# A change to a kernel

A Trainium2 kernel in raw Bass. Each change is traced through the code before it is run; then its result is given, and at the end why.

## The inputs

From the reference program:

~~~python
D_MODEL = 2048
BATCH = 1
SEQ = 256
DEPTH = 1
DEC_BATCH = 8
DEC_SEQ = 4
PAST_LEN = 256
PAGE_SIZE = 128
D_MIX = D_MODEL
CONV_CH = D_MIX // 2
CONV_W = 31
N_HEADS = 8
HEAD_DIM = (D_MIX - CONV_CH) // N_HEADS
ATT_W = N_HEADS * HEAD_DIM
ROT_DIM = HEAD_DIM // 4
ROPE_THETA = 500000.0
WINDOWS = (128, 512, 2048)
DILATIONS = (1, 4, 16)
Q_BLOCK = 128
WIN_MAX = max(WINDOWS)
ATT_SCALE = HEAD_DIM ** -0.5
IN_COLS = 2 * CONV_CH + 3 * ATT_W
N_ADA = 6
PEER_HEADS = 8
PEER_NKEYS = 128
PEER_DK = 128
PEER_TOPK = 16
N_EXPERTS = PEER_NKEYS * PEER_NKEYS
TOK_BLOCK = 128
EPS = 1e-6
kernel_name = 'hymba_conformer_dilated_peer_decode_step'
_drawn_inputs = setup_inputs
def setup_inputs(seed: int = 0) -> dict:
    key = jax.random.key(seed)
    ks = jax.random.split(key, 24)
    def nrm(k, shape, scale):
        return jax.random.normal(k, shape, jnp.float32) * scale
    lw = min(WIN_MAX, PAST_LEN)
    return {
        'x_prompt': nrm(ks[0], (BATCH, SEQ, D_MODEL), 1.0),
        'x_sample': nrm(ks[1], (DEC_BATCH, DEC_SEQ, D_MODEL), 1.0),
        'cache_k': nrm(ks[2], (DEPTH, DEC_BATCH, lw, N_HEADS, HEAD_DIM), 1.0),
        'cache_v': nrm(ks[3], (DEPTH, DEC_BATCH, lw, N_HEADS, HEAD_DIM), 1.0),
        'state_conv': nrm(ks[4], (DEPTH, DEC_BATCH, CONV_W - 1, CONV_CH), 0.5),
        'c_prompt': nrm(ks[5], (BATCH, D_MODEL), 1.0),
        'c_sample': nrm(ks[6], (DEC_BATCH, D_MODEL), 1.0),
        'w_ada': nrm(ks[7], (DEPTH, D_MODEL, N_ADA * D_MODEL), 0.1 * D_MODEL ** -0.5),
        'b_ada': nrm(ks[8], (DEPTH, N_ADA * D_MODEL), 0.01),
        'norm1_g': 1.0 + nrm(ks[9], (DEPTH, D_MODEL), 0.02),
        'w_in': nrm(ks[10], (DEPTH, D_MODEL, IN_COLS), D_MODEL ** -0.5),
        'conv_w': nrm(ks[11], (DEPTH, CONV_W, CONV_CH), CONV_W ** -0.5),
        'conv_b': nrm(ks[12], (DEPTH, CONV_CH), 0.01),
        'conv_ln_g': 1.0 + nrm(ks[13], (DEPTH, CONV_CH), 0.02),
        'conv_ln_b': nrm(ks[14], (DEPTH, CONV_CH), 0.01),
        'attn_out_g': 1.0 + nrm(ks[15], (DEPTH, N_HEADS, HEAD_DIM), 0.02),
        'w_out': nrm(ks[16], (DEPTH, D_MIX, D_MODEL), D_MIX ** -0.5),
        'norm2_g': 1.0 + nrm(ks[17], (DEPTH, D_MODEL), 0.02),
        'peer_wq': nrm(ks[18], (DEPTH, D_MODEL, PEER_HEADS * 2 * PEER_DK), D_MODEL ** -0.5),
        'peer_keys': nrm(ks[19], (DEPTH, PEER_HEADS, 2, PEER_NKEYS, PEER_DK), PEER_DK ** -0.5),
        'peer_u': nrm(ks[20], (DEPTH, N_EXPERTS, D_MODEL), D_MODEL ** -0.5),
        'peer_v': nrm(ks[21], (DEPTH, N_EXPERTS, D_MODEL), PEER_HEADS ** -0.5),
        'final_g': 1.0 + nrm(ks[22], (D_MODEL,), 0.02),
    }
def setup_inputs(seed=0):
    import zlib
    import numpy as np
    out = dict(_drawn_inputs(seed))
    spreads = {}
    factors = {'conv_b': 3.907,
     'conv_ln_g': 25.892,
     'conv_ln_b': 52.957,
     'final_g': 22.194,
     'attn_out_g': 18.397,
     'norm2_g': 14.639}
    for name, (base, spread) in spreads.items():
        noise = np.random.default_rng([zlib.crc32(name.encode()), seed]).standard_normal(out[name].shape)
        drawn = base * np.exp(spread * noise) if base else spread * noise
        out[name] = jnp.asarray(drawn.astype(out[name].dtype))
    for name, factor in factors.items():
        out[name] = (out[name] * factor).astype(out[name].dtype)
    return out
~~~

## The kernel

This version passes the check below. Parts that the changes do not touch are left out, as marked.

~~~python
from contextlib import ExitStack
import concourse.bass as bass
from concourse import mybir
F32 = mybir.dt.float32
F32R = mybir.dt.float32r
BF16 = mybir.dt.bfloat16
U32 = mybir.dt.uint32
ALU = mybir.AluOpType
ACT = mybir.ActivationFunctionType
AX_X = mybir.AxisListType.X
P = 128
D = 2048
KC = D // P
SEQ = 256
DB, DS = 8, 4
TS = DB * DS
T = SEQ + TS
NC = 1 + DB
# ... lines 19 to 21 left out
CT = 8
# ... lines 23 to 27 left out
H = 8
# ... lines 29 to 47 left out
UNIT = 1024
# ... lines 49 to 51 left out
ADA_FIRST = 8
ADA_MID = 8
ADA_MIXER = 4
ADA_BEFORE = ADA_FIRST + ADA_MID
ADA_LAST = ADA_TILES - ADA_BEFORE - ADA_MIXER
MID_QUAD = 2
Q_GLU = 0
Q_QKV = Q_GLU + CT
Q_OUT = Q_QKV + 12
Q_WQ = Q_OUT + KC // 2
Q_PEER = Q_WQ + KC // 2
CW = 32
# ... lines 64 to 80 left out
JOBS = [(0, 0), (0, 1), (1, 0), (2, 0), (3, 0), (1, 1), (4, 0), (5, 0), (6, 0), (7, 0)]
# ... lines 82 to 87 left out
V_LNG, V_LNB, V_CB, V_AG = 48, 56, 64, 72
V_CW = 80
V_ADA = V_CW + CT * CONV_W
V_N = V_ADA + N_ADA * KC
# ... lines 92 to 97 left out
def layer_kernel(nc, xT_d, cT_d, glu0_d, w_ada_d, w_in_d, w_out_d, w_q_d, keys_d, u_d, v_d, u_rows, v_rows, ck_d, cv_d,
# ... lines 99 to 112 left out
    hi = [sb(f"hi{s}", [P, UNIT], F32R) for s in range(4)]
    lo = [sb(f"lo{s}", [P, UNIT], F32R) for s in range(4)]
# ... lines 115 to 117 left out
    act_hi, act_lo = act_hl[:, :, 0, :], act_hl[:, :, 1, :]
    x_at = base[0]
    xT = sb("xT", [P, KC, T])
    mods_at = base[0]
    mods = sb("mods", [P, N_ADA * KC, NC])
    vecs = sb("vecs", [P, V_N])
# ... lines 124 to 128 left out
    m_g2 = sb("m_g2", [P, KC, NC])
    m_g5 = sb("m_g5", [P, KC, NC])
    tmp_s = sb("tmp_s", [P, 2, TS])
# ... lines 132 to 141 left out
    conv_y = at("conv_y", [P, CT, T], F32, zone + 17920)
# ... lines 143 to 155 left out
    head_inv = at("head_inv", [H, T], F32, zone + 27136)
    head_rows = at("head_rows", [H, H, P], F32, zone + 67072)
# ... lines 158 to 162 left out
    oT = qkvT[:, 2 * H:3 * H, :]
# ... lines 164 to 223 left out
    with ExitStack() as ctx:
        def sem(name):
            return ctx.enter_context(nc.semaphore(name))
        zb = ctx.enter_context(nc.psum_tensor("zb", [P, 4, 512], F32))
        vb = ctx.enter_context(nc.psum_tensor("vb", [P, 4, 512], F32))
# ... lines 229 to 233 left out
        lo_ready = sem("lo_ready")
        unit_used = sem("unit_used")
        z_free = sem("z_free")
# ... lines 237 to 249 left out
        row_turned = sem("row_turned")
        mods_ready = sem("mods_ready")
# ... lines 252 to 256 left out
        h_hi = sem("h_hi")
        h_half = sem("h_half")
        h_split = sem("h_split")
# ... lines 260 to 298 left out
        inv_spread = sem("inv_spread")
        o_normed = sem("o_normed")
        x1_step = sem("x1_step")
        x1_tile = sem("x1_tile")
# ... lines 303 to 354 left out
        def load(sp, q, s, dst_src):
            sp.wait_ge(lo_ready, 4 * q + s + 1)
            if isinstance(q, int) and q in tiles_before:
                sp.wait_ge(ada_used, 8 * tiles_before[q] - 8 + s + 1)
            if isinstance(q, int) and q == Q_PEER:
                sp.wait_ge(ahead_used, s + 1)
            sp.dma_start(raw[s][:, :] if dst_src[0] is None else dst_src[0], dst_src[1]).then_inc(raw_in[s], 16)
        def split_hi(act, q, s):
            act.wait_ge(raw_in[s], 16 * q + 16)
            act.wait_ge(unit_used, 4 * q + s + 1)
            if isinstance(q, int) and q in tiles_before:
                act.wait_ge(ada_used, 8 * tiles_before[q] - 4 + s + 1)
            if isinstance(q, int) and q == Q_PEER:
                act.wait_ge(ahead_used, 2 * AHEAD - 8 + s + 1)
            act.activation(hi[s][:, :], raw[s][:, :], ACT.Copy).then_inc(hi_ready, 1)
        def split_lo(dve, q, s):
            dve.wait_ge(hi_ready, 4 * q + s + 1)
            if isinstance(q, int) and q == Q_PEER:
                dve.wait_ge(ahead_used, 2 * AHEAD - 4 + s + 1)
            if isinstance(q, int) and q == Q_OUT:
# ... lines 375 to 387 stand in the diff
                    w_h, w_l = hi[s][:, j * P:(j + 1) * P], lo[s][:, j * P:(j + 1) * P]
                    pe.matmul(zb[:, bank, 0:T], w_h, act_hi[:, k, :], start=(k == 0), stop=False)
                    pe.matmul(zb[:, bank, 0:T], w_h, act_lo[:, k, :], start=False, stop=False)
                    last = pe.matmul(zb[:, bank, 0:T], w_l, act_hi[:, k, :], start=False, stop=(k == KC - 1))
                last.then_inc(unit_used, 1)
        @block.sync
        def _(sp):
            def load_ada(slots, n, waits):
                for k in range(8):
                    if waits:
                        sp.wait_ge(ada_used, 8 * n - 8 + k + 1)
                    sp.dma_start(slots[k][:, :], w_ada_d[n, k]).then_inc(tile_here[k], 16)
            def load_ada_beside(n0, count, q):
                for k in range(8):
                    if k < 4:
                        sp.wait_ge(lo_ready, 4 * q + k + 1)
                    else:
                        sp.wait_ge(unit_used, 4 * q + k - 3)
# ... lines 406 to 418 stand in the diff
            with sp.Fori(1, ADA_FIRST - 1) as n:
                load_ada(ada_first, n, True)
            load_in(0)
            load_ada(ada_first, ADA_FIRST - 1, True)
            for j in range(CT + 12):
# ... lines 424 to 426 left out
                if 0 <= h < 2 * ADA_MID:
                    for k in range(4):
                        sp.wait_ge(ada_used, 8 * ADA_FIRST + (4 * h - 3 + k if h else 0))
                        u = 4 * (h % 2) + k
# ... lines 431 to 440 stand in the diff
                        sp.wait_ge(ada_used, 8 * n - 8 + k + 1)
                    sp.dma_start(ada_last[k][:, :], w_ada_d[n, k]).then_inc(tile_here[k], 16)
            load_proj(Q_WQ, KC // 2, w_q_d)
            for u in range(2 * AHEAD):
                k = ahead_slot(u)
                if u < 4:
                    sp.wait_ge(lo_ready, 4 * Q_PEER + u + 1)
                elif u < 12:
                    sp.wait_ge(unit_used, 4 * Q_PEER + u % 4 + 1)
                else:
                    sp.wait_ge(ahead_used, u - 7)
                sp.dma_start(ahead_in[k][:, :], u_d[u // 2][:, UNIT * (u % 2):UNIT * (u % 2 + 1)]) \
                    .then_inc(first_in[u] if u < 4 else tile_here[u % 8], 16)
            def load_u(q, i2):
                for s in range(4):
                    load(sp, q, s, (None, u_d[i2 + s // 2][:, UNIT * (s % 2):UNIT * (s % 2 + 1)]))
# ... lines 457 to 473 left out
        def _(pool):
            pool.memset(c_wide[:, :, :], 0.0).then_inc(zero_ready, 1)
            pool.wait_ge(x_in, 16)
            pool.tensor_tensor(sq[:, :, :], xT[:, :, :], xT[:, :, :], ALU.mult).then_inc(sq_ready, 1)
            pool.wait_ge(vecs_in, 16)
            pool.wait_ge(mods_ready, ADA_FIRST + 2)
            with pool.Fori(0, CT) as ct:
# ... lines 481 to 486 left out
                pool.tensor_tensor(out, window, taps, ALU.mult).then_inc(prod_step, 1)
# ... lines 488 to 493 left out
                pool.tensor_tensor(conv_y[:, bass.ds(ct, 1), SEQ:T].rearrange("p c t -> p t c"), prod[:, :, 0:1],
                                   prod[:, :, 1:2], ALU.add).then_inc(conv_s_done, 1)
                pool.wait_ge(conv_s_done, ct + 1)
            pool.wait_ge(z_half, CT)
            pool.dma_start(conv_out, glu[:, :, SEQ:GW]).then_inc(hist_out, 16)
# ... lines 499 to 506 left out
            pool.wait_ge(unit_used, 4 * Q_OUT + 4)
# ... lines 508 to 516 left out
            for n in range(4, 32):
                if n in (8, 16):
                    g = n // 16
                    if g:
                        pool.wait_ge(score_ready, JOBS.index((0, 1)) + 1)
# ... lines 522 to 525 left out
            pool.wait_ge(prob_ready, len(JOBS))
            pool.dma_start(keysT[:, :, :], keys_d).then_inc(keys_in, 16)
            pool.wait_ge(h_split, 3)
            pool.dma_start(spill_d, xT[:, :, :].rearrange("p k t -> p (k t)")).then_inc(spilled, 16)
# ... lines 530 to 585 left out
            pool.wait_ge(y_out, 16 * 4)
        @block.scalar
        def _(act):
# ... lines 589 to 594 stand in the diff
                act.activation(rs[:, :], total, ACT.Sqrt, bias=eps, scale=1.0 / n).then_inc(root_ready, 1)
            for dst, src, arrived in ((cT[:, :, :], cT_d, c_in), (xT[:, :, :], xT_d, x_in),
                                      (consts[:, :], consts_d, consts_in), (vecs[:, :], vecs_d, vecs_in)):
                act.dma_start(dst, src).then_inc(arrived, 16)
            act.sem_inc(z_free, 4)
            act.sem_inc(row_copied, 2)
            act.sem_inc(g_copied, 2)
            act.wait_ge(c_in, 16)
            act.wait_ge(zero_ready, 1)
            act.activation(c_wide[:, :, 0:NC], cT[:, :, :], ACT.Silu).then_inc(silu_done, 1)
            def ada_out(n, b):
                act.wait_ge(row_turned, n + 1)
                act.wait_ge(ada_used, 8 * n + 8)
                rows = zb[:, b, :] if small_bank(n) is zb else vb[:, 1 + b, :]
                act.activation(ada_row[b][:, :], rows, ACT.Copy).then_inc(row_copied, 1)
            def first_tile(n, b):
                ada_out(n, b)
            def normed_hi(c, done, scale, shift):
# ... lines 613 to 618 left out
                act.activation(act_hi[:, 4 * c:4 * c + 4, :], hF[:, 4 * c:4 * c + 4, :], ACT.Copy).then_inc(h_hi, 1)
# ... lines 620 to 633 left out
            quad_hi(Q_GLU)
            first_tile(ADA_FIRST - 1, 1)
# ... lines 636 to 638 left out
            act.wait_ge(mods_ready, ADA_FIRST + 2)
            def mid_row(j):
                h = j - MID_QUAD
                if 0 <= h < 2 * ADA_MID and h % 2:
# ... lines 643 to 649 stand in the diff
            for j in range(12):
                if j < 11:
                    quad_hi(Q_QKV + 1 + j)
                else:
                    act.wait_ge(unit_used, 4 * Q_OUT + 4)
                pair = zb[:, 2 * (j % 2):2 * (j % 2) + 2, 0:T]
                act.activation(qkvT[:, 2 * j:2 * j + 2, :], pair, ACT.Copy).then_inc(qkv_evac, 1)
                mid_row(CT + j)
            for g in range(6):
                n = TOK_TILES[g // 2][1]
                act.wait_ge(v_turned, g + 1)
                act.activation(v_tok[0:n, g // 2, 512 * (g % 2):512 * (g % 2) + 512], vb[0:n, g % 4, :], ACT.Copy) \
                    .then_inc(v_copied, 1)
            act.wait_ge(ln_centred, 1)
            act.activation(sq_ln[:, :, :], conv_y[:, :, :], ACT.Square).then_inc(ln_sq, 1)
# ... lines 665 to 674 left out
            def probs_out(n):
# ... lines 676 to 679 left out
                if sample:
# ... lines 681 to 683 left out
                    act.activation(pT[0:TS, 256:384], vb[0:TS, 2, 256:384], ACT.Copy).then_inc(pT_ready, 1)
                else:
                    act.activation(pT[:, :], vb[:, 2, 0:384], ACT.Copy).then_inc(pT_ready, 1)
            def attention_out(n):
                g, sample = JOBS[n]
                if sample:
                    act.wait_ge(o_rows, g + 1)
                    act.activation(o_row[:, :], vb[:, 3, 256:384], ACT.Copy).then_inc(o_rows_copied, 1)
                act.wait_ge(o_ready, n + 1)
                if sample:
                    act.activation(oT[:, 4 * g:4 * g + 4, SEQ:T],
                                   vb[:, 3, 256:384].rearrange("p (h t) -> p h t", h=4), ACT.Copy) \
                        .then_inc(o_copied, 1)
                else:
                    act.activation(oT[:, g, 0:SEQ], vb[:, 3, 0:256], ACT.Copy).then_inc(o_copied, 1)
            def ada_step(k):
                if k % 2:
                    ada_out(ADA_BEFORE + k // 2, k // 2 % 2)
            exps(0)
            root(zb[:, 1, 0:T], CT * P, ln_sqsum, 1)
            for n in range(len(JOBS)):
# ... lines 705 to 708 left out
                for k in ada[1:2]:
                    ada_step(k)
                if n + 1 < len(JOBS):
# ... lines 712 to 717 stand in the diff
                        last = act.activation(conv_y[:, ct, :], conv_y[:, ct, :], ACT.Silu,
                                              bias=vecs[:, V_LNB + ct:V_LNB + ct + 1],
                                              scale=vecs[:, V_LNG + ct:V_LNG + ct + 1])
                    last.then_inc(ln_out, 1)
                if n == SILU_JOBS + 1:
                    act.wait_ge(ln_out, SILU_JOBS)
                    act.activation(act_hi[:, 0:CT, :], conv_y[:, :, :], ACT.Copy).then_inc(h_hi, 1)
# ... lines 725 to 740 stand in the diff
                n, b = ADA_BEFORE + ADA_MIXER + k, k % 2
                act.wait_ge(row_turned, n + 3)
                for c in range(4):
                    last = act.activation(m_g5[:, 4 * k + c, :], vb[:, 3, 64 * b + NC * c:64 * b + NC * c + NC],
                                          ACT.Identity, bias=vecs[:, V_ADA + 4 * n + c:V_ADA + 4 * n + c + 1])
                last.then_inc(mods_ready, 1)
            for j in range(KC // 2):
                if j > 1 and j % 2:
                    last_mods(j // 2 - 1)
                if j < KC // 2 - 1:
                    split_hi(act, Q_OUT + 2 + j, 0)
                act.wait_ge(x1_tile, j + 2)
                act.activation(hF[:, 2 * j:2 * j + 2, :], xT[:, 2 * j:2 * j + 2, :], ACT.Square).then_inc(sq_ready, 1)
                if j < KC // 2 - 1:
                    for s in range(1, 4):
                        split_hi(act, Q_OUT + 2 + j, s)
# ... lines 757 to 762 left out
            act.wait_ge(h_split, 3)
            def score_copy(j):
# ... lines 765 to 767 left out
                act.activation(s_q[j % 2][:, :, :], vb[:, j % 2, :].rearrange("p (k d) -> p k d", k=4), ACT.Copy) \
                    .then_inc(s_copied, 1)
            for j in range(KC // 2):
                b = j % 2
                if j == 2:
                    act.wait_ge(spilled, 16)
                    act.wait_ge(hs_turned, 1)
                    for b2 in range(2):
                        act.activation(h_rows[b2][:, :, :], vb[:, 2 * b2:2 * b2 + 2, :], ACT.Copy).then_inc(hs_copied, 1)
                    for r in (0, NGT):
# ... lines 778 to 784 stand in the diff
                    last_mods(ADA_LAST - 1)
                act.activation(qpT[:, 2 * j:2 * j + 2, :], zb[:, 2 * b:2 * b + 2, 0:T], ACT.Copy).then_inc(qp_copied, 1)
                if j >= 2:
# ... lines 788 to 791 left out
            act.activation(s_s[:, :, :], vb[:, 3, :].rearrange("p (k d) -> p k d", k=4), ACT.Copy).then_inc(s_copied, 1)
# ... lines 793 to 796 left out
            def picks_out(tt):
                t0, n = TOK_TILES[tt]
                act.wait_ge(picks_turned, tt + 1)
                for c, dst in enumerate((i1T, i2T, gT)):
                    act.activation(dst[:, t0:t0 + n], zb[:, 2, c * P:c * P + n], ACT.Copy) \
                        .then_inc(picks_copied, 1)
            def ahead_out(i):
                act.wait_ge(ahead_used, 2 * i + 2)
                act.activation(gl_ahead[:, i, :], zb[:, i % 2, 0:ND], ACT.Gelu).then_inc(ahead_gelu, 1)
# ... lines 806 to 819 left out
            def gate_block(blk, b, first):
# ... lines 821 to 823 left out
                for k in range(4):
# ... lines 825 to 828 left out
                    act.activation(out, rows, ACT.Copy).then_inc(g_copied, 1)
# ... lines 830 to 839 left out
            def round_w(e, pp, par):
                out = w_first[par] if pp == 0 else w_rest[pp - 1]
                act.wait_ge(w_mid, e + 1)
                act.activation(out[:, :, 0, :], w_f[:, :, :], ACT.Copy).then_inc(w_hi_done, 1)
            def weigh_hi(g, pp, par):
# ... lines 845 to 848 left out
                act.activation(out[:, :, 0, :], w_f[:, :, :], ACT.Copy).then_inc(w_hi_done, 1)
            def keep_sums():
                act.activation(ys[:, :], vb[:, 2, :], ACT.Copy).then_inc(ys_copied, 1)
            def beside(n):
# ... lines 853 to 858 left out
                if n == token_unit(TS - 1) + 5:
                    act.wait_ge(ys_turned, 1)
                    act.activation(y_kept[:, :, :].rearrange("p k t -> p (k t)"), vb[:, 2, :], ACT.Copy).then_inc(ys_kept, 1)
# ... lines 862 to 908 left out
        def _(pe):
            pe.sem_inc(unit_used, 4)
            pe.sem_inc(row_turned, 2)
            pe.sem_inc(g_ready, 2)
# ... lines 913 to 933 left out
            def turn_row(n, b):
                pe.wait_ge(row_copied, n + 3)
                pe.wait_ge(mods_ready, n + 2)
                bank = small_bank(n)
                for c in range(4):
                    at_c = 64 * b + NC * c
                    last = pe.matmul(bank[:, 3, at_c:at_c + NC], ada_row[b][:, c * P:(c + 1) * P], sel,
# ... lines 941 to 948 left out
            pe.wait_ge(sq_ready, 1)
            channel_sum(vb[:, 2, 0:T], sq, KC, stat_ready)
            for n in range(1, ADA_FIRST):
# ... lines 952 to 962 stand in the diff
                if 2 <= h <= 2 * ADA_MID and h % 2 == 0:
                    turn_row(ADA_FIRST + h // 2 - 1, (h // 2 - 1) % 2)
            pe.wait_ge(masks_in, 16)
            pe.wait_ge(qkv_evac, KV_PAIRS)
            pe.wait_ge(mods_ready, ADA_BEFORE + 2)
# ... lines 968 to 975 left out
            for i in range(4):
                if i == 1:
                    pe.wait_ge(v_copied, 6)
                elif i >= 2:
# ... lines 980 to 1065 left out
            channel_sum(zb[:, 1, 0:T], sq_ln, CT, ln_sqsum)
            pe.wait_ge(root_ready, 2)
            for n in range(len(JOBS)):
                ada, more = ada_steps(n), n + 1 < len(JOBS)
# ... lines 1070 to 1078 left out
                mix_values(n, 0)
                for k in ada[2:3]:
                    ada_step(k)
                mix_values(n, 1)
# ... lines 1083 to 1100 stand in the diff
                pe.wait_ge(sq_ready, j + 2)
                for k in range(2):
                    done = pe.matmul(vb[:, 0, 0:T], ones, hF[:, bass.ds(2 * j + k, 1), :], start=(first and k == 0),
                                     stop=(last and k == 1))
# ... lines 1105 to 1120 stand in the diff
                    pe.wait_ge(s_copied, j - 1)
                for hp in range(2 * j, 2 * j + 2):
                    for tt in range(2):
                        at_hp = NK * (2 * tt + hp % 2)
                        pe.matmul(vb[:, j % 2, at_hp:at_hp + NK], qpT[:, hp, P * tt:P * tt + P], keysT[:, hp, :],
                                  start=True, stop=True)
# ... lines 1127 to 1135 stand in the diff
                for r in (0, NGT):
                    last = pe.matmul(vb[r:r + NGT, k // 4, P * (k % 4):P * (k % 4) + P], hF[:, k, ND:T], ident,
                                     start=True, stop=True)
            last.then_inc(hs_turned, 1)
            pe.wait_ge(keys_in, 16)
            q_pair(2)
# ... lines 1142 to 1144 left out
            for j in range(3, KC // 2):
                q_pair(j)
# ... lines 1147 to 1192 left out
            def u_quad(q, p, pp, n=None):
                for s in range(4):
# ... lines 1195 to 1197 left out
                    pe.wait_ge(lo_ready, 4 * q + s + 5)
                    for j in range(8):
                        k = 8 * (s % 2) + j
                        w_h, w_l = hi[s][:, j * P:(j + 1) * P], lo[s][:, j * P:(j + 1) * P]
# ... lines 1202 to 1206 left out
                    last.then_inc(unit_used, 1)
                    if n is not None:
                        beside(n + s)
            def v_unit(q, g, c, par):
                s, bank = c % 4, c % 2
                pe.wait_ge(vb_free, KC * g + c + 1)
                pe.wait_ge(lo_ready, 4 * q + s + 5)
# ... lines 1214 to 1221 left out
                last.then_inc(unit_used, 1)
# ... lines 1223 to 1280 left out
            for k in range(KC):
                if k % 4 == 0:
                    pe.wait_ge(sq_ready, KC // 2 + 2 + k // 4)
                last = pe.matmul(zb[:, 0, 0:T], ones, sq[:, k, :], start=(k == 0), stop=(k == KC - 1))
            last.then_inc(stat_ready, 1)
        @block.vector
        def _(dve):
# ... lines 1288 to 1290 left out
                return ins.then_inc(dve_step, 1)
            def settle():
                dve.wait_ge(dve_step, steps[0])
# ... lines 1294 to 1299 stand in the diff
                settle()
            def batches(ap):
                return ap[:, :, SEQ:T].rearrange("p k (b s) -> p k b s", b=DB)
            def normed_samples(c, scale, shift):
                h = batches(hF[:, 4 * c:4 * c + 4, :])
                mark(dve.tensor_tensor(h, h, scale[:, 4 * c:4 * c + 4, 1:NC].unsqueeze(3).to_broadcast([P, 4, DB, DS]),
                                       ALU.mult))
                settle()
                dve.tensor_tensor(h, h, shift[:, :, 1:NC].unsqueeze(3).to_broadcast([P, 4, DB, DS]), ALU.add) \
                    .then_inc(h_ready, 1)
            def normed_lo(c, done, hi_done):
                dve.wait_ge(h_ready, done + c + 1)
                dve.wait_ge(h_hi, hi_done + c + 1)
                last = part_lo(4 * c, 4 * c + 4, hF[:, 4 * c:4 * c + 4, :])
                if c % 2:
                    last.then_inc((h_half, h_split)[c // 2], 1)
            def part_lo(k0, k1, src):
                return dve.tensor_tensor(act_lo[:, k0:k1, :], src, act_hi[:, k0:k1, :].bitcast(F32), ALU.subtract)
            dve.sem_inc(lo_ready, 4)
            dve.sem_inc(mods_ready, 2)
            dve.sem_inc(glu_ready, 1)
            dve.sem_inc(rope_done, 1)
            dve.sem_inc(vb_free, 2)
            dve.sem_inc(z_sum, 2)
            dve.sem_inc(x1_tile, 1)
            dve.wait_ge(vecs_in, 16)
            def take_mods(n, b):
                dve.wait_ge(row_turned, n + 3)
                dve.tensor_tensor(mods[:, bass.ds(4 * n, 4), :],
                                  small_bank(n)[:, 3, 64 * b:64 * b + 4 * NC].rearrange("p (c r) -> p c r", c=4),
                                  vecs[:, bass.ds(V_ADA + 4 * n, 4)].unsqueeze(2).to_broadcast([P, 4, NC]),
                                  ALU.add).then_inc(mods_ready, 1)
# ... lines 1332 to 1334 left out
            def first_norm(c):
                ks = slice(4 * c, 4 * c + 4)
                dve.wait_ge(mods_ready, 2 * c + 4)
# ... lines 1338 to 1370 left out
            def mid_mods(j):
                h = j - MID_QUAD - 1
                if 2 <= h <= 2 * ADA_MID and h % 2 == 0:
                    take_mods(ADA_FIRST + h // 2 - 1, (h // 2 - 1) % 2)
            dve.wait_ge(glu0_in, 16)
            taps = [(ct, w, len(turn)) for turn in CONV_TURNS for w in range(CONV_W) for ct in turn]
            def convolve(n0, n1):
                for n in range(n0, n1):
                    ct, w, turn = taps[n]
                    out = conv_y[:, ct, 0:SEQ]
                    window = glu[:, ct, w:w + SEQ]
                    tap = vecs[:, V_CW + CONV_W * ct + w:V_CW + CONV_W * ct + w + 1]
                    if w == 0:
                        dve.tensor_scalar(out, window, tap, vecs[:, V_CB + ct:V_CB + ct + 1], ALU.mult, ALU.add) \
                            .then_inc(conv_step, 1)
                    else:
                        dve.wait_ge(conv_step, n - turn + 1)
                        dve.scalar_tensor_tensor(out, window, tap, out, ALU.mult, ALU.add).then_inc(conv_step, 1)
# ... lines 1389 to 1395 stand in the diff
                                  sig[:, 0:SEQ].unsqueeze(1), ALU.mult).then_inc(z_half, 1)
                new = row[:, :, GW_P:GW].rearrange("p c (b w) -> p (c b) w", b=DB)[:, :, HIST:GW_S]
                dve.tensor_tensor(new, zb[:, 2 * b, SEQ:T].rearrange("p (b s) -> p b s", b=DB),
                                  sig[:, SEQ:T].rearrange("p (b s) -> p b s", b=DB), ALU.mult) \
                    .then_inc(glu_ready, 1)
                dve.wait_ge(glu_ready, j + 2)
                dve.sem_inc(z_free, 2)
# ... lines 1403 to 1405 left out
            first = CONV_IN_GLU * (CT - 3)
            for j in range(12):
                mid_mods(CT + j)
                if j < 11:
                    quad_lo(Q_QKV + 1 + j)
                dve.wait_ge(qkv_evac, j + 1)
                dve.sem_inc(z_free, 2)
                convolve(first + (len(taps) - first) * j // 12, first + (len(taps) - first) * (j + 1) // 12)
            dve.wait_ge(conv_s_done, CT)
# ... lines 1415 to 1420 left out
            for i in range(4):
# ... lines 1422 to 1424 left out
                dve.tensor_tensor(r_t[:, :, :], (zb, vb)[i % 2][0:ROT, :, 0:T], sin, ALU.mult).then_inc(rope_step, 1)
                dve.tensor_tensor(rows, rows, cos, ALU.mult).then_inc(rope_step, 1)
                dve.wait_ge(rope_step, 2 * i + 2)
                dve.tensor_tensor(rows, rows, r_t[:, :, :], ALU.add).then_inc(rope_done, 1)
# ... lines 1429 to 1433 left out
            def front(n):
# ... lines 1435 to 1439 left out
                dve.scalar_tensor_tensor(sc[n % 2][:, 0:width], vb[:, n % 2, 0:width], SCALE,
                                         masks[:, neg:neg + width], ALU.mult, ALU.add).then_inc(masked, 1)
# ... lines 1442 to 1446 left out
            def back(n):
# ... lines 1448 to 1450 left out
                for c0, c1, c in JOB_COLS[sample]:
                    col = small[:, 6 * n + c + 2:6 * n + c + 3]
                    mark(dve.tensor_tensor_reduce(ex[n % 2][:, c0:c1], ex[n % 2][:, c0:c1],
                                                  masks[:, cnt + c0:cnt + c1], 1.0, 0.0, ALU.mult, ALU.add, col))
# ... lines 1455 to 1458 left out
                for c0, c1, c in JOB_COLS[sample]:
                    last = dve.tensor_scalar(ex[n % 2][:, c0:c1], ex[n % 2][:, c0:c1],
                                             small[:, 6 * n + c + 4:6 * n + c + 5], None, ALU.mult)
# ... lines 1462 to 1464 left out
            dve.tensor_tensor(conv_y[:, :, :], conv_y[:, :, :], over(rs[:, :], CT), ALU.mult).then_inc(ln_z, 1)
            def ada_step(k):
                if k and k % 2 == 0:
                    take_mods(ADA_BEFORE + k // 2 - 1, (k // 2 - 1) % 2)
            for n in range(len(JOBS)):
                ada = ada_steps(n)
# ... lines 1471 to 1476 stand in the diff
                    front(n + 1)
                for k in ada[2:4]:
# ... lines 1479 to 1520 stand in the diff
                ks = slice(4 * c, 4 * c + 4)
                mark(dve.tensor_tensor(hF[:, ks, :], xT[:, ks, :], over(rs[:, :], 4), ALU.mult))
# ... lines 1523 to 1530 stand in the diff
                settle()
                for r, row in rows:
                    dve.max_index(si_u[:, row, 0:8], sv[:, row, 0:8], src[:, r, :])
# ... lines 1534 to 1545 left out
            for j in range(KC // 2):
# ... lines 1547 to 1550 left out
                if j == 2:
                    for b2 in range(2):
                        dve.wait_ge(hs_copied, b2 + 1)
                        rest = h_rows[b2][NGT:ROWS, :, :]
# ... lines 1555 to 1561 stand in the diff
                best_keys(j)
            dve.wait_ge(s_copied, KC // 2 + 1)
            best_rows([(r, 32 + r) for r in range(4)], s_s, KC // 2)
            mark(dve.tensor_copy(io16[:, :], consts[:, K_IO16:K_IO16 + TOPK]))
            for tt, hn in enumerate(TOPK_HEADS):
# ... lines 1567 to 1569 left out
                mark(dve.tensor_tensor(cand[:, 0:hn, 0:16], first[:, :, 0:1].to_broadcast([P, hn, TOPK]), second, ALU.add))
                mark(dve.tensor_tensor(cand[:, 0:hn, 16:72].rearrange("n h (a b) -> n h a b", a=7),
                                       first[:, :, 1:8].unsqueeze(3).to_broadcast([P, hn, 7, 8]),
                                       second[:, :, 0:8].unsqueeze(2).to_broadcast([P, hn, 7, 8]), ALU.add))
                mark(dve.tensor_tensor(cand[:, 0:hn, 72:80], first[:, :, 8:16], second[:, :, 0:1].to_broadcast([P, hn, 8]),
                                       ALU.add))
# ... lines 1576 to 1630 left out
            dve.wait_ge(mods_ready, ADA_TILES + 2)
# ... lines 1632 to 1646 left out
            def add_halves(q, p, pp):
                b = pp % 2
                dve.wait_ge(unit_used, 4 * q + 8)
                halves = zb[:, 2 * b:2 * b + 2, 0:2 * ND].rearrange("p e (h t) -> p e t h", h=2)
                dve.tensor_reduce(zs[b][:, :, :], halves, AX_X, ALU.add).then_inc(z_sum, 1)
            def weigh(e, pp, par, gates_wait):
# ... lines 1653 to 1660 left out
                if pp == 0 and gates_wait is None:
# ... lines 1662 to 1665 left out
                dve.tensor_tensor(w_f[:, :, :].rearrange("p e (b t) -> p e b t", t=TB),
                                  values.rearrange("p e (b t) -> p e b t", t=TB), gates, ALU.mult).then_inc(w_mid, 1)
# ... lines 1668 to 1681 left out
            def column(t):
# ... lines 1683 to 1685 left out
                dve.tensor_scalar(w_col[t % 2][:, :], iota[:, 0:TS], consts[:, K_IOTA + t % TS:K_IOTA + t % TS + 1],
                                  w_s[:, t:t + 1], ALU.is_equal, ALU.mult).then_inc(w_col_ready, 1)
            def beside(n):
# ... lines 1689 to 1695 left out
                for i in batches_at(n, 6):
                    dve.wait_ge(hid_gelu, i + 1)
                    dve.tensor_tensor(w_s[:, 8 * i:8 * i + 8], hid_s[:, 8 * i:8 * i + 8],
                                      gT[:, ND + 8 * i:ND + 8 * i + 8], ALU.mult).then_inc(w_s_ready, 1)
# ... lines 1700 to 1718 left out
            def add_sums(q, g, c):
                dve.wait_ge(unit_used, 4 * q + c % 4 + 5)
                dve.tensor_tensor(acc[:, c, :, :], acc[:, c, :, :],
                                  vb[:, c % 2, 0:2 * ND].rearrange("p (h t) -> p h t", h=2), ALU.add).then_inc(vb_free, 1)
# ... lines 1723 to 1776 left out
            for c in range(KC):
# ... lines 1778 to 1780 left out
                dve.wait_ge(unit_used, 4 * q + c % 4 + 5)
# ... lines 1782 to 1788 left out
                if c % 4 == 3:
                    dve.wait_ge(vb_free, KC * (NG - 1) + c + 3)
                    dve.sem_inc(x2_ready, 1)
# ... lines 1792 to 1798 left out
def kernel(**a):
# ... lines 1800 to 1820 left out
    vecs = np.zeros((P, V_N), np.float32)
# ... lines 1822 to 1830 left out
    consts[:, K_SEL:K_SEL + NC] = np.tile(np.eye(CW, NC), (P // CW, 1))
# ... lines 1832 to 1877 left out
~~~

## The check

Each version is built for the chip and then run in the instruction-level simulator with its race detector on. The run must end, and the outputs must be finite and agree with the reference within bounds. A version can fail by a data race, a semaphore race, a deadlock, NaN or inf, wrong values, a read of memory that it has not written, or a refusal by the build. The simulator fills memory that was never written with NaN and refuses most reads of bytes that still belong to an earlier tile.

## Change 1, to the kernel above

~~~diff
--- before.py
+++ after.py
@@ -375,13 +375,25 @@
                 dve.wait_ge(cache_used, 25 + s)
             dve.tensor_tensor(lo[s][:, :], raw[s][:, :], hi[s][:, :].bitcast(F32), ALU.subtract) \
                 .then_inc(lo_ready, 1)
-        def project(pe, q, parity, tile=None, both_halves=None):
+        def open_unit(pe, q0, half, s, tile):
+            if half == 0:
+                pe.wait_ge(z_free, tile + s + 1)
+            pe.wait_ge(lo_ready, 4 * (q0 + half) + s + 5)
+            for j in range(8):
+                k = 8 * half + j
+                w_h, w_l = hi[s][:, j * P:(j + 1) * P], lo[s][:, j * P:(j + 1) * P]
+                pe.matmul(zb[:, s, 0:T], w_h, act_hi[:, k, :], start=(k == 0), stop=False)
+                pe.matmul(zb[:, s, 0:T], w_h, act_lo[:, k, :], start=False, stop=False)
+                last = pe.matmul(zb[:, s, 0:T], w_l, act_hi[:, k, :], start=False, stop=(k == KC - 1))
+            last.then_inc(unit_used, 1)
+        def open_quad(pe, q0, half, tile):
+            for s in range(4):
+                open_unit(pe, q0, half, s, tile)
+        def project(pe, q, parity, tile):
             for s in range(4):
                 bank = 2 * parity + s // 2
-                if s % 2 == 0 and tile is not None:
+                if s % 2 == 0:
                     pe.wait_ge(z_free, tile + s // 2 + 1)
-                if s % 2 and both_halves is not None:
-                    pe.wait_ge(h_split, both_halves)
                 pe.wait_ge(lo_ready, 4 * q + s + 5)
                 for j in range(8):
                     k = 8 * (s % 2) + j
@@ -406,13 +418,19 @@
                     sp.dma_start(ada_in[k][:, :], w_ada_d[n0, k]).then_inc(tile_here[k], 16)
                 with sp.Fori(1, count) as n:
                     load_ada(ada_in, n + n0, True)
+            def load_opening(q0, half, w_d):
+                for s in range(4):
+                    load(sp, q0 + half, s, (None, w_d[s][:, UNIT * half:UNIT * (half + 1)]))
             def load_proj(q0, count, w_d):
-                for s in range(4):
-                    load(sp, q0, s, (None, w_d[s // 2][:, UNIT * (s % 2):UNIT * (s % 2 + 1)]))
-                with sp.Fori(1, count) as j:
+                load_opening(q0, 0, w_d)
+                load_opening(q0, 1, w_d)
+                with sp.Fori(2, count) as j:
                     for s in range(4):
                         load(sp, q0 + j, s, (None, w_d[2 * j + s // 2][:, UNIT * (s % 2):UNIT * (s % 2 + 1)]))
             def load_in(j):
+                if j < 2:
+                    load_opening(Q_GLU, j, w_in_d)
+                    return
                 for s in range(4):
                     load(sp, Q_GLU + j, s, (None, w_in_d[2 * j + s // 2][:, UNIT * (s % 2):UNIT * (s % 2 + 1)]))
             load_ada(ada_first, 0, False)
@@ -431,10 +449,13 @@
                         sp.dma_start(ada_mid[k][:, :], w_ada_d[ADA_FIRST + h // 2, u]).then_inc(tile_here[u], 16)
             load_ada_beside(ADA_BEFORE, ADA_MIXER, Q_OUT)
             for j in range(KC // 2):
-                for s in range(4):
-                    load(sp, Q_OUT + j, s, (None, w_out_d[2 * j + s // 2][:, UNIT * (s % 2):UNIT * (s % 2 + 1)]))
+                if j < 2:
+                    load_opening(Q_OUT, j, w_out_d)
+                else:
+                    for s in range(4):
+                        load(sp, Q_OUT + j, s, (None, w_out_d[2 * j + s // 2][:, UNIT * (s % 2):UNIT * (s % 2 + 1)]))
                 if j == 0:
-                    sp.wait_ge(inv_spread, 1)
+                    sp.wait_ge(inv_spread, 2)
                 n = ADA_BEFORE + ADA_MIXER + j // 2
                 for k in range(4 * (j % 2), 4 * (j % 2) + 4):
                     if j >= 2:
@@ -589,6 +610,16 @@
             def quad_hi(q):
                 for s in range(4):
                     split_hi(act, q, s)
+            def two_hi(q, s):
+                for i in range(s, s + 2):
+                    split_hi(act, q, i)
+            def next_hi(q0, j):
+                if j < 2:
+                    if j == 0:
+                        quad_hi(q0 + 1)
+                    two_hi(q0 + 2, 2 * j)
+                else:
+                    quad_hi(q0 + 1 + j)
             eps = consts[:, K_EPS:K_EPS + 1]
             def root(total, n, ready, k):
                 act.wait_ge(ready, k)
@@ -643,7 +674,7 @@
                     ada_out(ADA_FIRST + h // 2, h // 2 % 2)
             for j in range(CT):
                 b = j % 2
-                quad_hi(Q_GLU + 1 + j)
+                next_hi(Q_GLU, j)
                 act.wait_ge(glu_ready, j + 1)
                 act.activation(sig[:, :], zb[:, 2 * b + 1, 0:T], ACT.Sigmoid).then_inc(sig_ready, 1)
                 mid_row(j)
@@ -712,6 +743,8 @@
                     exps(n + 1)
                 for k in ada[2:3]:
                     ada_step(k)
+                if n == len(JOBS) - 2:
+                    split_hi(act, Q_OUT, 0)
                 if 0 < n <= SILU_JOBS:
                     act.wait_ge(ln_z, 1)
                     for ct in range(CT * (n - 1) // SILU_JOBS, CT * n // SILU_JOBS):
@@ -725,16 +758,21 @@
                 attention_out(n)
                 for k in ada[3:4]:
                     ada_step(k)
+                if n == len(JOBS) - 2:
+                    split_hi(act, Q_OUT, 1)
             act.wait_ge(o_copied, len(JOBS))
             act.activation(sq_at[:, :, :], oT, ACT.Square).then_inc(o_sq, 1)
             act.activation(head_rows[:, :, :], ident[0:H, 0:H].unsqueeze(2).to_broadcast([H, H, P]), ACT.Copy)
-            quad_hi(Q_OUT)
+            two_hi(Q_OUT, 2)
             act.wait_ge(o_sum, 1)
             act.activation(head_inv[:, :], vb[0:H, 0, 0:T], ACT.Sqrt, bias=eps[0:H], scale=1.0 / E) \
                 .then_inc(root_ready, 1)
-            act.wait_ge(o_normed, 1)
-            act.activation(act_hi[:, CT:KC, :], oT, ACT.Copy).then_inc(h_hi, 1)
-            quad_hi(Q_OUT + 1)
+            two_hi(Q_OUT + 1, 0)
+            for half in range(2):
+                act.wait_ge(o_normed, half + 1)
+                act.activation(act_hi[:, CT + 4 * half:CT + 4 * half + 4, :], oT[:, 4 * half:4 * half + 4, :], ACT.Copy) \
+                    .then_inc(h_hi, 1)
+            two_hi(Q_OUT + 1, 2)
             act.wait_ge(h_split, 2)
             act.wait_ge(k_out_done, 16)
             def last_mods(k):
@@ -778,7 +816,7 @@
                         last = act.activation(pick[r:r + NGT, :], ident[r:r + NGT, r:r + NGT], ACT.Copy)
                     last.then_inc(hs_copied, 1)
                 if j < KC // 2 - 1:
-                    quad_hi(Q_WQ + 1 + j)
+                    next_hi(Q_WQ, j)
                 else:
                     act.wait_ge(unit_used, 4 * Q_PEER + 4)
                 if j == 1:
@@ -952,11 +990,11 @@
                 first_tile(n, n % 2, False)
             turn_row(ADA_FIRST - 1, 1)
             pe.wait_ge(h_half, 1)
-            for j in range(CT + 12):
-                if j < CT:
-                    project(pe, Q_GLU + j, j % 2, 2 * j, 1)
-                else:
-                    project(pe, Q_GLU + j, j % 2, 2 * j)
+            open_quad(pe, Q_GLU, 0, 0)
+            pe.wait_ge(h_split, 1)
+            open_quad(pe, Q_GLU, 1, 0)
+            for j in range(2, CT + 12):
+                project(pe, Q_GLU + j, j % 2, 2 * j)
                 h = j - MID_QUAD
                 if 0 <= h < 2 * ADA_MID:
                     ada_quad(ada_mid * 2, ADA_FIRST + h // 2, h // 2 % 2, h % 2)
@@ -1083,18 +1121,26 @@
                 for k in ada[3:4]:
                     ada_step(k)
             turn_row(ADA_BEFORE + ADA_MIXER - 1, 1)
+            def out_unit(half, s):
+                open_unit(pe, Q_OUT, half, s, 2 * (CT + 12))
+            pe.wait_ge(mods_ready, ADA_BEFORE + ADA_MIXER + 2)
+            pe.wait_ge(h_half, 2)
+            out_unit(0, 0)
             pe.wait_ge(o_sq, 1)
-            pe.wait_ge(mods_ready, ADA_BEFORE + ADA_MIXER + 2)
             for h in range(H):
                 window = K_HEAD + H - 1 - h
                 last = pe.matmul(vb[0:H, 0, 0:T], consts[:, window:window + H], sq_at[:, h, :], start=(h == 0),
                                  stop=(h == H - 1))
             last.then_inc(o_sum, 1)
+            out_unit(0, 1)
             pe.wait_ge(inv_ready, 1)
-            for h in range(H):
-                last = pe.matmul((zb if h < 4 else vb)[:, h % 4, 0:T], head_rows[:, h, :], head_inv[:, :],
-                                 start=True, stop=True)
-            last.then_inc(inv_spread, 1)
+            for half in range(2):
+                if half:
+                    pe.wait_ge(o_normed, 1)
+                for h in range(4 * half, 4 * half + 4):
+                    last = pe.matmul(vb[:, h % 4, 0:T], head_rows[:, h, :], head_inv[:, :], start=True, stop=True)
+                last.then_inc(inv_spread, 1)
+                out_unit(0, 2 + half)
             def out_pair(j, b):
                 project(pe, Q_OUT + j, b, 2 * (CT + 12) + 2 * j)
             def square_sum(j, first, last):
@@ -1105,16 +1151,20 @@
                 return done
             pe.wait_ge(h_split, 2)
             for j in range(KC // 2):
-                out_pair(j, j % 2)
+                if j < 2:
+                    out_unit(1, 2 * j)
+                    out_unit(1, 2 * j + 1)
+                else:
+                    out_pair(j, j % 2)
                 if j:
                     square_sum(j - 1, j == 1, False)
                 ada_quad(ada_last, ADA_BEFORE + ADA_MIXER + j // 2, j // 2 % 2, j % 2)
                 if j % 2 == 0 and j:
                     turn_row(ADA_BEFORE + ADA_MIXER + j // 2 - 1, (j // 2 - 1) % 2)
             square_sum(KC // 2 - 1, False, True).then_inc(stat_ready, 1)
-            pe.wait_ge(h_half, 2)
+            pe.wait_ge(h_half, 3)
             def q_pair(j):
-                project(pe, Q_WQ + j, j % 2, 2 * (CT + 12 + KC // 2) + 2 * j, 3)
+                project(pe, Q_WQ + j, j % 2, 2 * (CT + 12 + KC // 2) + 2 * j)
             def key_scores(j):
                 pe.wait_ge(qp_copied, j + 1)
                 if j >= 2:
@@ -1127,9 +1177,10 @@
                     last = pe.matmul(vb[TS * (hp // 4):TS * (hp // 4) + TS, 3, NK * (hp % 4):NK * (hp % 4) + NK],
                                      qpT[:, hp, SEQ:T], keysT[:, hp, :], start=True, stop=True)
                 last.then_inc(s_ready, 1)
-            q_pair(0)
+            open_quad(pe, Q_WQ, 0, 2 * (CT + 12 + KC // 2))
             turn_row(ADA_TILES - 1, 1)
-            q_pair(1)
+            pe.wait_ge(h_split, 3)
+            open_quad(pe, Q_WQ, 1, 2 * (CT + 12 + KC // 2))
             pe.wait_ge(h_ready, 8)
             pe.wait_ge(mods_ready, ADA_TILES + 2)
             for k in range(KC):
@@ -1294,6 +1345,16 @@
             def quad_lo(q):
                 for s in range(4):
                     split_lo(dve, q, s)
+            def two_lo(q, s):
+                for i in range(s, s + 2):
+                    split_lo(dve, q, i)
+            def next_lo(q0, j):
+                if j < 2:
+                    if j == 0:
+                        quad_lo(q0 + 1)
+                    two_lo(q0 + 2, 2 * j)
+                else:
+                    quad_lo(q0 + 1 + j)
             def inverse_rms(k):
                 dve.wait_ge(root_ready, k)
                 mark(dve.reciprocal(rs[:, :], rs[:, :]))
@@ -1389,7 +1450,7 @@
             for j in range(CT):
                 b = j % 2
                 mid_mods(j)
-                quad_lo(Q_GLU + 1 + j)
+                next_lo(Q_GLU, j)
                 dve.wait_ge(sig_ready, j + 1)
                 row = glu[:, j:j + 1, :]
                 dve.tensor_tensor(row[:, :, HIST:GW_P], zb[:, 2 * b:2 * b + 1, 0:SEQ],
@@ -1471,6 +1532,8 @@
                 for k in ada[0:1]:
                     ada_step(k)
                 back(n)
+                if n == len(JOBS) - 1:
+                    two_lo(Q_OUT, 0)
                 for k in ada[1:2]:
                     ada_step(k)
                 if n + 1 < len(JOBS):
@@ -1479,42 +1542,52 @@
                     ada_step(k)
                 if n == SILU_JOBS + 1:
                     dve.wait_ge(h_hi, 5)
-                    part_lo(0, CT, conv_y[:, :, :])
+                    part_lo(0, CT, conv_y[:, :, :]).then_inc(h_half, 1)
             take_mods(ADA_BEFORE + ADA_MIXER - 1, 1)
             dve.wait_ge(mods_ready, ADA_BEFORE + ADA_MIXER + 2)
             scale_rows(m_a2, 4, V_G2)
             gate_rows(m_g2, 2)
-            quad_lo(Q_OUT)
+            two_lo(Q_OUT, 2)
             dve.wait_ge(root_ready, 3)
             dve.reciprocal(head_inv[:, :], head_inv[:, :]).then_inc(inv_ready, 1)
-            dve.wait_ge(inv_spread, 1)
-            for h in range(H):
-                last = dve.scalar_tensor_tensor(oT[:, h, :], oT[:, h, :], vecs[:, V_AG + h:V_AG + h + 1],
-                                                (zb if h < 4 else vb)[:, h % 4, 0:T], ALU.mult, ALU.mult)
-            last.then_inc(o_normed, 1)
-            dve.wait_ge(h_hi, 6)
-            dve.wait_ge(o_normed, 1)
-            part_lo(CT, KC, oT).then_inc(h_split, 1)
-            with dve.Fori(0, KC // 4) as m:
+            for half in range(2):
+                split_lo(dve, Q_OUT + 1, half)
+                dve.wait_ge(inv_spread, half + 1)
+                for h in range(4 * half, 4 * half + 4):
+                    last = dve.scalar_tensor_tensor(oT[:, h, :], oT[:, h, :], vecs[:, V_AG + h:V_AG + h + 1],
+                                                    vb[:, h % 4, 0:T], ALU.mult, ALU.mult)
+                last.then_inc(o_normed, 1)
+            for half in range(2):
+                dve.wait_ge(h_hi, 6 + half)
+                dve.wait_ge(o_normed, 1 + half)
+                last = part_lo(CT + 4 * half, CT + 4 * half + 4, oT[:, 4 * half:4 * half + 4, :])
+            last.then_inc(h_split, 1)
+            two_lo(Q_OUT + 1, 2)
+            def residual(j, b, used):
+                dve.wait_ge(unit_used, used)
+                for t in range(2):
+                    gate = m_g2[:, bass.ds(2 * j + t, 1), 0]
+                    x = xT[:, bass.ds(2 * j + t, 1), 0:SEQ]
+                    dve.scalar_tensor_tensor(x, zb[:, 2 * b + t:2 * b + t + 1, 0:SEQ], gate, x, ALU.mult, ALU.add)
+                dve.wait_ge(x1_tile, j + 1)
+                for t in range(2):
+                    gate = m_g2[:, bass.ds(2 * j + t, 1), 1:NC].rearrange("p k b -> p (k b)")
+                    last = dve.tensor_tensor(tmp_s[:, t, :].rearrange("p (b s) -> p b s", b=DB),
+                                             zb[:, 2 * b + t, SEQ:T].rearrange("p (b s) -> p b s", b=DB),
+                                             gate.unsqueeze(2).to_broadcast([P, DB, DS]), ALU.mult)
+                last.then_inc(x1_step, 1)
+                dve.wait_ge(x1_step, j + 1)
+                dve.sem_inc(z_free, 2)
+                x = xT[:, bass.ds(2 * j, 2), SEQ:T]
+                dve.tensor_tensor(x, x, tmp_s[:, :, :], ALU.add).then_inc(x1_tile, 1)
+            residual(0, 0, 4 * (Q_OUT + 1) + 6)
+            quad_lo(Q_OUT + 2)
+            residual(1, 1, 4 * (Q_OUT + 1) + 8)
+            with dve.Fori(1, KC // 4) as m:
                 for b in range(2):
                     j = 2 * m + b
                     quad_lo(Q_OUT + 1 + j)
-                    dve.wait_ge(unit_used, 4 * (Q_OUT + j) + 8)
-                    for t in range(2):
-                        gate = m_g2[:, bass.ds(2 * j + t, 1), 0]
-                        x = xT[:, bass.ds(2 * j + t, 1), 0:SEQ]
-                        dve.scalar_tensor_tensor(x, zb[:, 2 * b + t:2 * b + t + 1, 0:SEQ], gate, x, ALU.mult, ALU.add)
-                    dve.wait_ge(x1_tile, j + 1)
-                    for t in range(2):
-                        gate = m_g2[:, bass.ds(2 * j + t, 1), 1:NC].rearrange("p k b -> p (k b)")
-                        last = dve.tensor_tensor(tmp_s[:, t, :].rearrange("p (b s) -> p b s", b=DB),
-                                                 zb[:, 2 * b + t, SEQ:T].rearrange("p (b s) -> p b s", b=DB),
-                                                 gate.unsqueeze(2).to_broadcast([P, DB, DS]), ALU.mult)
-                    last.then_inc(x1_step, 1)
-                    dve.wait_ge(x1_step, j + 1)
-                    dve.sem_inc(z_free, 2)
-                    x = xT[:, bass.ds(2 * j, 2), SEQ:T]
-                    dve.tensor_tensor(x, x, tmp_s[:, :, :], ALU.add).then_inc(x1_tile, 1)
+                    residual(j, b, 4 * (Q_OUT + j) + 8)
             dve.wait_ge(x1_tile, KC // 2 + 1)
             inverse_rms(4)
             for c in range(4):
@@ -1523,8 +1596,8 @@
                 settle()
                 normed_samples(c, m_a2, mods[:, 3 * KC + 4 * c:3 * KC + 4 * c + 4, :])
                 if c:
-                    normed_lo(c - 1, 4, 6)
-            normed_lo(3, 4, 6)
+                    normed_lo(c - 1, 4, 7)
+            normed_lo(3, 4, 7)
             def best_rows(rows, src, k):
                 for r, row in rows:
                     mark(dve.max(sv[:, row, 0:8], src[:, r, :]))
@@ -1555,7 +1628,7 @@
                         dve.tensor_tensor(rest, vb[NGT:ROWS, 2 * b2:2 * b2 + 2, :], rest.bitcast(F32), ALU.subtract) \
                             .then_inc(hs_split, 1)
                 if j < KC // 2 - 1:
-                    quad_lo(Q_WQ + 1 + j)
+                    next_lo(Q_WQ, j)
                 dve.wait_ge(qp_copied, j + 1)
                 dve.sem_inc(z_free, 2)
             for j in range(KC // 2 - 2, KC // 2):
~~~

### Trace

1. Hunks in the diff's order.
   - `open_unit`/`open_quad` are new: bank `zb[:, s]`, four column tiles opened over the first half of K, then the second. `project` loses its optional arguments.
   - SP: `load_opening` loads half-rows of four tiles. `load_proj` and `load_in` use it for quads 0 and 1.
   - SP output phase: the same for `Q_OUT`. The wait after j = 0 becomes `inv_spread` 2.
   - ACT: `two_hi`, `next_hi`. The GLU loop uses `next_hi`.
   - ACT attention: `split_hi` of `Q_OUT` slots 0 and 1 moves into job 8. The tail splits `o_normed` and `h_hi` into halves and puts `two_hi(Q_OUT + 1, 0)` before them.
   - ACT queries: `next_hi`.
   - PE: the GLU opening. The output opening interleaves `out_unit` with the head sums, the spread goes through `vb` in two halves, `h_half` goes to 3, and the query pass gets an opening.
   - DVE: `two_lo`, `next_lo`, earlier `Q_OUT` splits, an `h_half` increment, `o_normed` by halves, `residual`, and `normed_lo` based at 7.

2. GLU opening, PE. `z_free` starts at 4 and `open_unit` waits for 1, 2, 3, 4, so all four banks open. Half 0 uses k = 0..7 behind `h_half` 1; half 1 uses k = 8..15 behind `h_split` 1. `start` is true only at k = 0 and `stop` only at k = 15, each bank holding one group. Are the stationary data right? Slot s of quad `q0 + half` holds `w_d[s][:, UNIT*half:...]`, which is k = 8·half + j of tile s. They match. At j = 2, `project` waits for 5 and 6, which pair 0's release (4 + 2) gives.

3. Are the GLU banks read before they are complete? `unit_used` starts at 4. ACT at j = 0 splits quad 1 (waits 5..8), then quad 2 slots 0 and 1, waiting for 9 and 10. Ten means quad 1, slot 1 is done, so banks 0 and 1 are complete before `sig` reads bank 1. At j = 1, `two_hi(Q_GLU + 2, 2)` waits for 11 and 12, covering banks 2 and 3. At j = 2, `quad_hi(3)` ends at 16, pair 2 complete. The last trip, j = 7, ends at 36, pair 7. DVE follows through `sig_ready`. SP's quad 2 slot 0 waits `lo_ready` 9, which is 4 plus quads 0 and 1's first five splits; those wait on nothing from quad 2. The opening advances.

4. Query opening. Its tile base is 56 and its bank waits are 57..60. The 28 earlier pairs release 56, giving 60 with the initial 4. `h_half` reaches 3: the GLU norm, the new increment on `part_lo(0, CT, ...)`, and the query norm. `h_hi` now gains one more in the output phase, so the query base 7 agrees with the waits 6 and 7 before it. These counts hold.

5. New PSUM users in the output opening. `out_unit(0, 0)` writes `zb[:, 0]` after `mods_ready >= 22`; 22 needs all twenty `take_mods`, hence the last `turn_row` and its row copy. The `z_free` waits 41..44 are met by 4 + 40. Banks `vb[:, 0..3]` now receive both halves of the spread. `vb[:, 0]` held `o_sum`, read by ACT before `root_ready` 3, and PE waits `inv_ready`. The second half waits `o_normed` 1, which DVE raises after reading the first. No overwrite is seen there.

6. Early `split_hi(act, Q_OUT, 0)`, in job 8: is `hi[0]` free of cached data? `split_lo` for `Q_OUT` waits `cache_used` 25 + s, so those slots serve another purpose during attention. What sits in `hi` is decided by omitted lines; that cannot be settled from the printed ones.

7. Now the waits at the end of attention, in each queue's order.
   - SP, j = 0: `load_opening(Q_OUT, 0, w_out_d)`, then `sp.wait_ge(inv_spread, 2)`, then `ada_last` loads; at j = 1, `load_opening(Q_OUT, 1, w_out_d)`.
   - PE: `out_unit(0, 0)`, head sums, `out_unit(0, 1)`, `inv_ready`; half 0 of the spread, `inv_spread` = 1, `out_unit(0, 2)`; then `pe.wait_ge(o_normed, 1)`, half 1, `inv_spread` = 2.
   - ACT: `two_hi(Q_OUT, 2)`, `o_sum`, square root, `two_hi(Q_OUT + 1, 0)`, then `act.wait_ge(o_normed, 1)`.
   - DVE: `two_lo(Q_OUT, 2)`, `root_ready` 3, reciprocal; half 0: `split_lo(dve, Q_OUT + 1, 0)`, then `dve.wait_ge(inv_spread, 1)`, four products, `o_normed` = 1.

8. Can DVE pass its `split_lo(dve, Q_OUT + 1, 0)`? `Q_OUT` is 20, so it waits `hi_ready >= 85`. ACT makes the 85th increment in `split_hi(act, 21, 0)`, which waits `raw_in[0] >= 16·21 + 16 = 352`. Only the load of quad 21, slot 0, brings that value, and SP issues it at j = 1, after `inv_spread` 2. PE brings `inv_spread` to 2 only after `o_normed` 1. DVE brings `o_normed` to 1 only after this split. The cycle is SP → PE → DVE → ACT → SP.

9. Does another increment break the cycle? `o_normed` is raised on one printed line, inside the DVE loop. `inv_spread` stands at 1 after PE's first half. Could quad 21 be loaded elsewhere? `load_proj(Q_WQ, ...)` comes later on the same SP queue, and `load_ada_beside` raises `tile_here`, not `raw_in`. ACT cannot skip either: it blocks on `raw_in[0]` in program order. Before the change SP waited for `inv_spread` 1, which came after a spread that needed nothing of quad 21, with ACT and DVE splitting quad 21 only after `o_normed`. Moving the splits earlier while the SP wait stands before the load, and now asks for 2, closes the ring.

10. Remaining places, briefly. `residual(0, 0, 4 * 21 + 6)` waits 90, which is quad 21, slot 1, so banks 0 and 1; `residual(1, ...)` waits 92. In the loop m = 1, b = 0, j = 2 splits quad 23 and waits 4·22 + 8 = 96, pair 2 complete. `quad_lo(Q_OUT + 2)` sits between the two residuals and needs nothing of the second. The new slices and APs keep the operand kinds already in use.

11. Weighing. The ring of step 8 is met on every schedule, because each link is program order on one queue plus a semaphore with a single printed source. The `hi` slot question of step 6 would be met slightly earlier, but it is only possible and its lines are unseen. The opening patterns for GLU and queries close on counts. The forecast is a hang with SP on `inv_spread` 2, PE on `o_normed` 1, ACT on `raw_in[0]` and DVE on `hi_ready`.

Verdict before the run: it deadlocks (chance of passing: 3 in 100).

### Result

The version failed with a data race.

~~~text
PsumBankConflict: PSUM bank conflict (core 0): PE WRITE(zb) and the earlier DVE READ(zb) both use PSUM bank 3, partitions 0-31, and nothing orders them: the earlier instruction is DVE instruction #26 and engine PE is only synchronized with DVE instructions through #25.
Prior Instruction I-20016 : DVE TensorTensor wait:S[row_turned]>=10 out=[dt.float32@mods_71_set+252:[[864, 128], [1, 36]]] in=[dt.float32@zb_set+1600:[[2048, 128], [1, 36]], dt.float32@vecs_72_set+356:[[424, 128], [1, 4], [0, 9]]] op=AluOpType.add  update:S[mods_ready]++1
Current Instruction I-5208 :  PE Matmult wait:S[lo_ready]>=8 out=[dt.float32@zb_set+1536:[[2048, 128], [1, 288]]] in=[dt.float32r@act_hl_69_set:[[9216, 128], [1, 288]], dt.float32r@hi3_56_set:[[1024, 128], [1, 128]]] start_tensor_calc=True stop_tensor_calc=False tile_size=(128, 128) tile_position=(0, 0) 
~~~

## Trying a fix

The PE matmul waits `lo_ready` 8, so it is GLU half 0, slot 3, in `zb[:, 3]`. The earlier DVE add waits `row_turned` 10 = n + 3: `take_mods` of tile 7, reading bank 3. `turn_row(ADA_FIRST - 1, 1)` only fills it. Formerly bank 3 was first written by pair 0's slots behind `h_split` 1, which follows `mods_ready` 10. `open_quad` now writes it behind `h_half` 1, which does not cover that read. PE must wait `mods_ready` 2 + 8 before slot 3; waiting there leaves slots 0 to 2 early. The output opening already waits 22. The ring of steps 8 and 9 stands behind this fault: quad 21 must be loaded before SP waits `inv_spread` 2. That wait stays, since the `ada_last` slots likely reuse spread data.

~~~diff
--- before.py
+++ after.py
@@ -450,7 +450,8 @@
             load_ada_beside(ADA_BEFORE, ADA_MIXER, Q_OUT)
             for j in range(KC // 2):
-                if j < 2:
-                    load_opening(Q_OUT, j, w_out_d)
-                else:
+                if j == 0:
+                    load_opening(Q_OUT, 0, w_out_d)
+                    load_opening(Q_OUT, 1, w_out_d)
+                elif j > 1:
                     for s in range(4):
                         load(sp, Q_OUT + j, s, (None, w_out_d[2 * j + s // 2][:, UNIT * (s % 2):UNIT * (s % 2 + 1)]))
@@ -991,5 +992,8 @@
             turn_row(ADA_FIRST - 1, 1)
             pe.wait_ge(h_half, 1)
-            open_quad(pe, Q_GLU, 0, 0)
+            for s in range(4):
+                if s == 3:
+                    pe.wait_ge(mods_ready, ADA_FIRST + 2)
+                open_unit(pe, Q_GLU, 0, s, 0)
             pe.wait_ge(h_split, 1)
             open_quad(pe, Q_GLU, 1, 0)
~~~

Tile 7's row is turned before the new wait, so DVE can reach `mods_ready` 10 without the opening. Quad 21's loads wait only `lo_ready` 85 to 88, raised by quad 20's splits before DVE needs `inv_spread`, so the ring opens. `raw_in` counts keep their order. The remaining risk is the early `Q_OUT` split in job 8, whose `ada_used` wait rests on the unseen step schedule, and unseen users of the `hi` slots or `vb` banks. Chance of passing: 77 in 100.

The patched version passed the check.

The pass confirms that the wait at s = 3 and the earlier loads of quad 21 together suffice under this check; the patched version was not run on a chip. Neither edit was tested alone. Only slot 3 gives up some of its early start. In the cause, "by pair 0's slots" is false: pair 0 wrote banks 0 and 1, and `bank = 2 * parity + s // 2` reaches bank 3 with pair 1. In the forecast, "wait only `lo_ready`" leaves out the `tiles_before` branch, whose table is not printed. That the `ada_last` slots reuse spread data was a guess at left-out lines.

## Why change 1 failed

The Trainium skill's page on PSUM gives the rule: two engines must be ordered per bank and quadrant, whatever columns they touch. On a chip such an overlap raises `PSUM_COLLISION`, and colliding reads mostly get wrong data; here it needs a late read, since three units of matmuls stand between. Before the change, the `h_split` wait inside pair 0 ordered all later writes, bank 3's included. The second fault's rule: a load must not stand, in its queue, behind a wait that needs its own data.

The trace in hindsight. Step 2 went wrong. "`z_free` starts at 4 ... so all four banks open" took a seeded count as proof that bank 3 was free, without asking who else uses it. Printed lines answer: `turn_row` writes `bank[:, 3, at_c:at_c + NC]`, `take_mods` reads `small_bank(n)[:, 3, ...]`, and PE's own wait in `turn_row` is only `mods_ready` n + 2 = 9. The removed `pe.wait_ge(h_split, both_halves)` was never traced for what it had protected. The definition of `small_bank` is not printed; the message confirms `zb` for tile 7.

Steps 7 to 9 describe a second fault whose counts (85, 352) recount correctly. It lies far later, in the output phase, so step 11 was wrong to forecast it as the result. The patched version lacks it: SP issues all of quad 21's loads before it waits for `inv_spread` 2. The hang itself was never run. The question that step 6 left open, the early `Q_OUT` splits in job 8, brought no fault in the passing run. The counts 36, 60, 90, 92 and 96 hold.

To carry over. When a change opens more PSUM banks earlier or drops a wait, list every other reader and writer of each bank, small side uses included, and find the wait that orders them; a semaphore met by its seed orders nothing.
